# A change to a kernel

A Trainium2 kernel in Tile. Each change is traced through the code before it is run; then its result is given, and at the end why.

## The inputs

From the reference program:

~~~python
D_MODEL = 1024
BATCH = 1
SEQ = 512
DEPTH = 1
HEAD_DIM = 128
DN_HEADS = D_MODEL // 256
DN_WIDTH = DN_HEADS * HEAD_DIM
CONV_WIDTH = 4
CHUNK = 64
SWA_GROUPS = ((128, 1), (512, 4), (2048, 16))
N_GROUPS = 3
SWA_HEADS = D_MODEL // 256
SWA_WIDTH = SWA_HEADS * HEAD_DIM
ROPE_DIM = HEAD_DIM // 4
ROPE_THETA = 500000.0
N_BRANCHES = 2
EPS = 1e-6
NEG_INF = -1e30
IN_SIZES = (3 * DN_WIDTH, DN_WIDTH, DN_HEADS, DN_HEADS,
            N_GROUPS * SWA_WIDTH, N_GROUPS * SWA_WIDTH, N_GROUPS * SWA_WIDTH, SWA_WIDTH,
            N_BRANCHES * D_MODEL)
IN_COLS = sum(IN_SIZES)
DEPTH_2 = 2
N_MEM = 256
GRID_W = 64
Q_BLOCK = 128
NEG_INF_2 = -1e30
D_FF = 2816
MLA_HEADS = 8
MLA_Q_LORA = 256
MLA_KV_LORA = 128
MLA_NOPE = 64
MLA_ROPE = 32
MLA_QK = MLA_NOPE + MLA_ROPE
MLA_V = 64
ROPE_THETA_2 = 10000.0
SWA_HEADS_2 = 4
SWA_KV_HEADS = 2
SWA_GROUP = SWA_HEADS_2 // SWA_KV_HEADS
SWA_DH = 64
SWA_WINDOW = 128
NA_HEADS = 4
NA_DH = 64
NA_KR = 8
NA_KC = 16
MEM_HEADS = 4
def setup_inputs(seed=0):
    out = dict(first_inputs(seed))
    for name, value in second_inputs(seed + 1).items():
        if name != "x":
            out[name + "_2"] = value
    return out
def setup_inputs(seed=0):
    import zlib
    import numpy as np
    out = dict(_drawn_inputs(seed))
    spreads = {}
    factors = {'norm_w': 3.901,
     'dn_dt_bias': 8.0,
     'dn_norm_w': 5.719,
     'q_norm_w': 8.0,
     'k_norm_w': 8.0,
     'ffn1_norm_2': 4.515,
     'mla_q_norm_2': 6.844,
     'mla_kv_norm_2': 3.129,
     'mla_q_gain_2': 6.515,
     'mla_k_gain_2': 6.236,
     'swa_q_gain_2': 8.0,
     'swa_k_gain_2': 8.0,
     'swa_sink_2': 6.525,
     'na_q_gain_2': 8.0,
     'na_k_gain_2': 8.0,
     'mem_norm_x_2': 8.0,
     'mem_norm_m_2': 8.0,
     'mem_q_gain_2': 8.0,
     'mem_k_gain_2': 8.0,
     'ffn2_norm_2': 7.004}
    for name, (base, spread) in spreads.items():
        noise = np.random.default_rng([zlib.crc32(name.encode()), seed]).standard_normal(out[name].shape)
        drawn = base * np.exp(spread * noise) if base else spread * noise
        out[name] = __import__('jax').numpy.asarray(drawn.astype(out[name].dtype))
    for name, factor in factors.items():
        out[name] = (out[name] * factor).astype(out[name].dtype)
    return out
~~~

## The kernel

This version passes the check below. Parts that the changes do not touch are left out, as marked.

~~~python
from contextlib import ExitStack
import numpy as np
import concourse.bass as bass
import concourse.tile as tile
from concourse import mybir
F32 = mybir.dt.float32
F32R = mybir.dt.float32r
BF16 = mybir.dt.bfloat16
AF = mybir.ActivationFunctionType
OP = mybir.AluOpType
AX = mybir.AxisListType
T = 512
D = 1024
KD = D // 128
L2 = 2
FF = 2816
NFF = FF // 128
HFF = NFF // 2
EPS = 1e-6
NEG = -1e30
CH = 2176
def _cols(v, n):
    return np.ascontiguousarray(v.reshape(n, 128).T)
def _ktile(w):
    k, c = w.shape
    return np.ascontiguousarray(w.reshape(k // 128, 128, c).transpose(1, 0, 2)).reshape(128, -1)
def _chunks(w, width):
    return np.stack([_ktile(w[:, i:i + width]) for i in range(0, w.shape[1], width)])
class Packer:
    def __init__(self):
        self.parts, self.at, self.n = [], {}, 0
    def add(self, name, a):
        a = np.asarray(a, np.float32).reshape(128, -1)
        self.at[name] = (self.n, a.shape[1])
        self.parts.append(a)
        self.n += a.shape[1]
    def array(self):
        return np.ascontiguousarray(np.concatenate(self.parts, axis=1))
def _rows(v):
    v = np.asarray(v, np.float32).reshape(1, -1)
    return np.broadcast_to(v, (128, v.shape[1]))
def _rope_tables(theta):
    inv = np.float32(1) / (np.float32(theta) ** (np.arange(0, 32, 2, dtype=np.float32) / np.float32(32)))
    if theta == 500000.0:
        inv = np.float32(theta) ** (-np.arange(0, 32, 2, dtype=np.float32) / np.float32(32))
    ang = np.arange(T, dtype=np.float32)[:, None] * inv[None, :]
    return np.cos(ang).astype(np.float32), np.sin(ang).astype(np.float32)
# ... lines 48 to 63 left out
def _masks_inverse():
    a = np.arange(128)
    same = (a[:, None] // 64) == (a[None, :] // 64)
    parts = [np.where(same & (a[:, None] <= a[None, :]), 0.0, NEG)]
    for b in (1, 2, 4, 8, 16, 32):
        m = ((a[:, None] // (2 * b)) == (a[None, :] // (2 * b))) & (a[:, None] // b > a[None, :] // b)
        parts.append(np.where(m, -1.0, 0.0))
        if b == 1:
            parts.append(np.where(m.T, -1.0, 0.0))
    return np.stack(parts, 1).reshape(128, 1024)
MASKS = {"maskT": 0, "M1": 1, "M1T": 2, "M2": 3, "M4": 4, "M8": 5, "M16": 6, "M32": 7}
def _bias_swa():
    q = np.arange(128)[:, None, None]
    h = np.arange(4)[None, :, None]
    k = np.arange(384)[None, None, :] - 128
    dist = np.abs(q - k)
    slope = (2.0 ** (-2.0 * (h + 1))).astype(np.float32)
    return np.where(dist <= 128, -slope * dist.astype(np.float32), np.float32(NEG)).astype(np.float32).reshape(128, -1)
# ... lines 82 to 95 left out
def prep(I):
    I = {k: np.asarray(v) for k, v in I.items()}
    A = {}
# ... lines 99 to 125 left out
    p.add("alog", _rows(np.tile(I["dn_a_log"][0], 4)))
    p.add("dt", _rows(np.tile(I["dn_dt_bias"][0], 4)))
# ... lines 128 to 189 left out
    A = {k: np.ascontiguousarray(v, np.float32) for k, v in A.items()}
    return A, (P0.at, P1.at, P2.at)
class Prog:
    def __init__(self, ctx, tc, A, at, O):
        self.tc, self.nc, self.A, self.at, self.O = tc, tc.nc, A, at, O
        P = lambda n, b, **k: ctx.enter_context(tc.tile_pool(name=n, bufs=b, **k))
# ... lines 196 to 205 left out
        PS = bass.MemoryType.PSUM
        self.q_acc = P("acc", 3, space=PS)
        self.q_s = P("ss", 3, space=PS)
        self.q_t = P("st", 2, space=PS)
        self.due, self.clock, self.bg = [], 0, []
    def start(self):
        self.cst = self.const("cst", self.at[0])
        self.ident = self.c("ident")
        self.ones = self.c("ones")
        self.half = self.p_c.tile([128, 1], F32, name="half")
        self.nc.vector.memset(self.half, -0.5)
    def later(self, n, fn, *a):
        self.due.append((self.clock + n, len(self.due), fn, a))
    def tick(self, steps=1):
        self.clock += 1
        while True:
            run = [d for d in self.due if d[0] <= self.clock]
            if not run:
                break
            d = min(run, key=lambda d: d[0])
            self.due.remove(d)
            d[2](*d[3])
        for _ in range(steps):
            self.step()
    def step(self):
        while self.bg:
            try:
                next(self.bg[0])
                return True
            except StopIteration:
                self.bg.pop(0)
        return False
    def flush(self):
        while self.due:
            self.tick(0)
        while self.step():
            pass
    def const(self, name, at, tag=None):
        n = self.A[name].shape[1]
        t = self.p_c.tile([128, n], F32, name=name, tag=tag or name)
        self.nc.sync.dma_start(t, self.A[name])
        return t, at
    def c(self, name, src=None):
        t, at = src or self.cst
        o, n = at[name]
        return t[:, o:o + n]
    def b(self, dt=F32):
        return self.p_b.tile([128, 512], dt, name="b", tag="b")
    def p(self):
        return self.p_p.tile([128, 768], F32, name="p", tag="p")
    def pt(self):
        return self.p_pt.tile([128, 768], F32, name="pt", tag="pt")
    def x4(self, dt=F32R):
        return self.p_x.tile([128, 4, 512], dt, name="x", tag="x")
    def h(self, dt=F32):
        return self.p_h.tile([128, 4, 512], dt, name="h", tag="h")
    def acc(self):
        return self.q_acc.tile([128, 512], F32, name="acc", tag="acc")
    def ss(self):
        return self.q_s.tile([128, 512], F32, name="ss", tag="ss")
    def st(self):
        return self.q_t.tile([128, 512], F32, name="st", tag="st")
    def small(self, n=32):
        assert n <= 32
        return self.p_s.tile([128, 32], F32, name="s", tag="s", bufs=20)[:, :n]
    def chunk(self, ap, parts=1, low=None):
# ... lines 272 to 274 left out
        h = self.p_w.tile([128, CH], F32R, name="wh", tag="wh")
        l = self.p_w.tile([128, CH], F32R, name="wl", tag="wl")
        for o in range(0, n, CH // 2):
            m = min(CH // 2, n - o)
            r = self.p_raw.tile([128, CH // 2], F32, name="raw", tag="raw")
# ... lines 280 to 285 left out
        return h[:, :n], l[:, :n]
    def chunk3(self, ap, k, parts=1, low=None):
        h, l = self.chunk(ap, parts, low)
        return h.rearrange("p (k c) -> p k c", k=k), l.rearrange("p (k c) -> p k c", k=k)
    def split(self, src, hi, lo, scale=None):
        nc = self.nc
        if scale is None:
            nc.scalar.activation(hi, src, AF.Copy)
            nc.vector.tensor_tensor(lo, src, hi.bitcast(F32), op=OP.subtract)
        else:
            nc.scalar.activation(hi, src, AF.Copy, scale=scale)
            nc.vector.scalar_tensor_tensor(lo, src, scale, hi.bitcast(F32), op0=OP.mult, op1=OP.subtract)
    def gemm_f(self, ps, wh, wl, c0, c1, x, first=True, last=True):
        mm = self.nc.tensor.matmul
        n = len(x)
        for k, (xh, xl) in enumerate(x):
            a, b = wh[:, k, c0:c1], wl[:, k, c0:c1]
            mm(ps, a, xh, start=first and k == 0, stop=False)
            mm(ps, a, xl, start=False, stop=False)
            mm(ps, b, xh, start=False, stop=last and k == n - 1)
    def gemm_f2(self, pa, pb, wh, wl, c0, x, late=1):
        mm = self.nc.tensor.matmul
        n = len(x)
        for ks in (range(n - late), range(n - late, n)):
            for ps, c in ((pa, c0), (pb, c0 + 128)):
                for k in ks:
                    a, b = wh[:, k, c:c + 128], wl[:, k, c:c + 128]
                    mm(ps, a, x[k][0], start=k == 0, stop=False, skip_group_check=True)
                    mm(ps, a, x[k][1], start=False, stop=False, skip_group_check=True)
                    mm(ps, b, x[k][0], start=False, stop=k == n - 1, skip_group_check=True)
    def gemm_t(self, ps, x, sel, wh, wl, c0, c1, ks=None):
        mm = self.nc.tensor.matmul
        n = len(x)
        part = dict(skip_group_check=True) if ks else {}
        for k in ks or range(n):
            a, b = sel(x[k][0]), sel(x[k][1])
            mm(ps, a, wh[:, k, c0:c1], start=k == 0, stop=False, **part)
            mm(ps, a, wl[:, k, c0:c1], start=False, stop=False, **part)
            mm(ps, b, wh[:, k, c0:c1], start=False, stop=k == n - 1, **part)
    def turn(self, ps, src, n=4):
        for i in range(n):
            self.nc.tensor.transpose(ps[:, i * 128:(i + 1) * 128], src(i), self.ident)
    def rsqrt(self, out, ms, scale, eps=EPS):
        n = ms.shape[1]
        self.nc.vector.tensor_scalar(out, ms, scale, eps, op0=OP.mult, op1=OP.add)
        self.nc.gpsimd.tensor_tensor(out, out, self.half.to_broadcast([128, n]), op=OP.pow)
    def norm_split(self, xt, gain, out=None, n=T, parts_first=False):
        return Norm(self, xt, gain, out, n, parts_first)
    def col_sums(self, acc, sels):
        ps = self.st()
        for i, s in enumerate(sels):
            self.nc.tensor.matmul(ps[:, i:i + 1], s(acc), self.ones[:, 0:1], start=True, stop=True)
        return ps[:, :len(sels)]
    def row_ps(self, cols):
        ps = self.ss()
        for i in range(4):
            self.nc.tensor.matmul(ps[:, i * 128:(i + 1) * 128], cols[:, i:i + 1].to_broadcast([128, 128]),
                                  self.ident, start=True, stop=True)
        return ps
    def row(self, cols, R=None):
        ps = self.row_ps(cols)
        if R is None:
            R = self.p_r.tile([128, 512], F32, name="R", tag="R")
        self.nc.scalar.activation(R, ps, AF.Copy)
        return R
    def piped(self, items, lag=2):
        n = len(items)
        for i in range(n + lag + 1):
            for stage, j in ((1, i - lag), (0, i), (2, i - lag - 1)):
                if 0 <= j < n:
                    items[j][stage]()
            yield
    def pipe(self, items, lag=2, steps=1):
        for _ in self.piped(items, lag):
            self.tick(steps)
class Norm:
    def __init__(self, g, xt, gain, out=None, n=T, parts_first=False):
        self.g, self.acc, self.parts, self.n = g, None, [], n
        for k in range(KD):
            if out is None and k % 4 == 0:
                hi, lo = g.x4(), g.x4()
            xh, xl = out[k] if out else (hi[:, k % 4], lo[:, k % 4])
            g.split(xt(k), xh, xl, gain[:, k:k + 1])
            self.parts.append((xh, xl))
            if not parts_first:
                self.acc = self.add(self.acc, xt(k), None)
# ... lines 372 to 375 left out
    def add(self, acc, x, scale, engine=None):
        g, nc = self.g, self.g.nc
        sq = g.b()[:, :self.n]
        if scale is None:
            nc.scalar.activation(sq, x, AF.Square)
        else:
            nc.scalar.activation(sq, x, AF.Square, scale=scale)
        if acc is None:
            return sq
        (engine or nc.gpsimd).tensor_tensor(acc, acc, sq, op=OP.add)
        return acc
    def cols(self, extra=()):
        if self._rc is None:
            g = self.g
            sels = [nat(i) for i in range(self.n // 128)] + list(extra)
            self._rc = g.p_s.tile([128, 8], F32, name="rc", tag="rc", bufs=3)[:, :len(sels)]
            g.rsqrt(self._rc, g.col_sums(self.acc, sels), 1.0 / D)
        return self._rc
    def row(self):
        if self._R is None:
            self._R = self.g.row(self.cols())
        return self._R
def nat(i):
    return lambda t: t[:, i * 128:(i + 1) * 128]
def mod4(r):
    return lambda t: t[:, r:T:4]
def by_col(t):
    return t.rearrange("p (r c) -> p c r", r=8)
def bc(col, n):
    return col[:, :, None].to_broadcast([128, col.shape[1], n])
def tview(xt):
    return lambda k: xt[k // 4][:, k % 4]
def hs(h):
    return slice(h * 128, (h + 1) * 128)
def v3(t):
    return t.rearrange("p (h i) -> p h i", h=4)
def first_block(g):
    nc, A = g.nc, g.A
    xt = [g.h(), g.h()]
    X = tview(xt)
    g.start()
    nc.sync.dma_start(X(0), A["x"][0])
    wba = g.chunk3(A["w_ba"], 8)
    for k in range(1, KD):
        nc.sync.dma_start(X(k), A["x"][k])
    norm = g.norm_split(X, g.c("norm_w"), parts_first=True)
    nw = g.chunk3(A["w_qkv"][2], 8, 1, nc.gpsimd)
    x = norm.parts
    c1 = g.const("c1", g.at[1], tag="c12")
    C = lambda n: g.c(n, c1)
    cb = g.p_c.tile([128, 8, 128], BF16, name="cb", tag="cbt")
# ... lines 427 to 430 left out
    CB = lambda n: cb[:, MASKS[n]][:, None].to_broadcast([128, 4, 128])
    identb = g.p_c.tile([128, 128], BF16, name="identb")
    nc.vector.tensor_copy(identb, g.ident)
    psba = g.acc()
    g.gemm_f(psba, *wba, 0, 128, x)
    col = g.p_s.tile([128, 12, 16], F32, name="col", bufs=1)
    cv = lambda i: col[:, i]
# ... lines 438 to 440 left out
    def rates():
        rc = norm.cols([mod4(i) for i in range(4)])
        R = norm.row()
        ba = g.b()
        nc.vector.tensor_tensor(ba[:8], psba[:8], R[:8], op=OP.mult)
        g.later(1, rates2, ba)
    def rates2(ba):
        ps = g.st()
# ... lines 449 to 462 left out
    def decays():
        ps = g.st()
        nc.tensor.matmul(ps[:, 0:16], C("tri"), cv(GG), start=True, stop=True)
        nc.tensor.matmul(ps[:, 16:32], C("suf"), cv(GG), start=True, stop=True)
        nc.scalar.activation(col[:, EGC:EGC + 2].rearrange("p a b -> p (a b)"), ps[:, :32], AF.Exp)
        nc.vector.tensor_tensor(cv(FK), cv(EGC), cv(BETA), op=OP.mult)
    conv = C("conv").rearrange("p (m j) -> p m j", m=12)
    qkv, sums = {}, {}
    def conv_tile(ps, which, h):
# ... lines 472 to 479 left out
        o = qkv[which][:, h]
        nc.scalar.activation(o, y, AF.Silu)
        if which < 2:
            sq = g.b()
            nc.scalar.activation(sq, o, AF.Square)
            g.later(2, sum_tile, which, h, sq)
    def sum_tile(which, h, sq):
# ... lines 487 to 490 left out
        if h == 3:
            s = sums.pop(which)
            if which == 1:
                g.rsqrt(cv(RK), s[:, :16], 1.0)
                nc.vector.tensor_tensor(cv(RKB), cv(RK), cv(BETA), op=OP.mult)
                g.bg.append(keys())
            else:
                g.rsqrt(cv(RQ), s[:, :16], 128.0, EPS * 128.0)
    S = {}
    egl = g.p_s.tile([128, 4, 2, 4], F32, name="egl", bufs=1)
    dts = {}
    def keys():
# ... lines 503 to 505 left out
        for h in range(4):
# ... lines 507 to 511 left out
            nc.vector.tensor_tensor(k4[:, h], k4[:, h], psk, op=OP.mult)
            yield
        S["kbg"], S["kdec"] = g.h(), g.h()
        for p in range(4):
# ... lines 516 to 518 left out
            nc.vector.tensor_tensor(v3(S["kdec"][:, p]), v3(ps), bc(cp(EGS, p), 128), op=OP.mult)
            yield
    def values():
        S["vb"] = g.h()
        for p in range(4):
            ps = g.st()
            g.turn(ps, lambda h: qkv[2][:, h, hs(p)])
            nc.vector.tensor_tensor(v3(S["vb"][:, p]), v3(ps), bc(cp(BETA, p), 128), op=OP.mult)
            yield
    def decay(p):
        G = g.b()
        nc.gpsimd.tensor_tensor(v3(G), C("tri")[:, None].to_broadcast([128, 4, 128]), bc(cp(GG, p), 128), op=OP.mult)
        return G
    def between(p):
        G = decay(p)
        yield
        ps = g.ss()
        nc.tensor.matmul(ps, C("suf"), G, start=True, stop=False)
        nc.tensor.matmul(v3(ps), identb, CB("maskT"), start=False, stop=True)
        dts[p] = g.b()
        nc.scalar.activation(dts[p], ps, AF.Exp)
    def gram(name, p, rhs):
        if name not in S:
            S[name] = g.h()
        ps = g.ss()
        for h in range(4):
            nc.tensor.matmul(ps[:, hs(h)], qkv[1][:, h, hs(p)], rhs[:, h, hs(p)], start=True, stop=True)
        nc.vector.tensor_tensor(S[name][:, p], ps, dts[p], op=OP.mult)
    def key_grams():
        for p in range(4):
            yield from between(p)
            yield
            gram("N", p, S["kb"])
        S.pop("kb")
    def query_grams():
        S["qe"] = g.h()
        G = decay(0)
        for p in range(4):
            yield
            ps, eg = g.ss(), g.b()
            nc.tensor.matmul(ps, g.ones, G, start=True, stop=True)
            nc.scalar.activation(eg, ps, AF.Exp)
            nc.gpsimd.tensor_copy(egl[:, p], v3(eg)[:, :, 63:128:64].rearrange("p h c -> p c h"))
            nc.vector.tensor_tensor(S["qe"][:, :, hs(p)], qkv[0][:, :, hs(p)], v3(eg), op=OP.mult)
            if p < 3:
                G = decay(p + 1)
            yield
            gram("at", p, qkv[0])
            dts.pop(p)
        qkv.clear()
    for n, which in enumerate((1, 2, 0)):
        qkv[which] = g.h()
        for half in range(2):
            wh, wl = nw if n == 0 and half == 0 else g.chunk3(A["w_qkv"][which * 2 + half], 8, 1, nc.gpsimd)
            for j in range(2):
                ps = g.acc()
                g.gemm_f(ps, wh, wl, j * 128, j * 128 + 128, x)
                if n == 0 and half == 0 and j == 0:
                    rates()
                conv_tile(ps, which, half * 2 + j)
                g.tick(2 if n < 2 else 5)
        if which == 2:
            g.bg += [values(), key_grams()]
    while g.step():
        pass
    rc, R = norm.cols(), norm.row()
    g.bg.append(query_grams())
    idb = g.ident[:, None].to_broadcast([128, 4, 128])
    Ts, Us = {}, {}
    N4 = S.pop("N")
    T4 = g.h()
    for p in range(4):
        N = N4[:, p]
        Ts[p], Us[p] = T4[:, p], g.b()
        ps = g.st()
        g.turn(ps, lambda h: N[:, hs(h)])
        nc.vector.tensor_tensor(v3(Ts[p]), v3(ps), CB("M1"), op=OP.mult)
        nc.vector.tensor_tensor(v3(Ts[p]), v3(Ts[p]), idb, op=OP.add)
        nc.gpsimd.tensor_tensor(v3(Us[p]), v3(N), CB("M1T"), op=OP.mult)
        nc.gpsimd.tensor_tensor(v3(Us[p]), v3(Us[p]), idb, op=OP.add)
    Xs = {}
    def part(t, b, i):
        return t.rearrange("p (h n two b) -> p h n two b", h=4, two=2, b=b)[:, :, :, i]
    def packed(ps, b):
        return ps[:, :256].rearrange("p (h n b) -> p h n b", h=4, b=b)
    def inv_mm(ps, lhsT, rhs):
        for h in range(4):
            nc.tensor.matmul(ps[:, h], lhsT[:, hs(h)], rhs[:, h], start=True, stop=True)
    def inv_x(p, b):
        ps = packed(g.ss(), b)
        inv_mm(ps, N4[:, p], part(Ts[p], b, 0))
        Xs[p] = g.p()[:, :512]
        nc.gpsimd.memset(Xs[p], 0.0)
        m = cb[:, MASKS[f"M{b}"]].rearrange("p (n two b) -> p n two b", two=2, b=b)[:, :, 0]
        nc.vector.tensor_tensor(part(Xs[p], b, 0), ps, m[:, None].to_broadcast([128, 4, 64 // b, b]), op=OP.mult)
    def inv_tu(p, b):
        X = Xs.pop(p)
        if b < 32:
            pst = packed(g.acc(), b)
            inv_mm(pst, Us[p], part(X, b, 0))
            t = part(Ts[p], b, 0)
            nc.vector.tensor_tensor(t, t, pst, op=OP.add)
        psu = packed(g.st(), b)
        u = part(Us[p], b, 1)
        inv_mm(psu, X, u)
        nc.vector.tensor_tensor(u, u, psu, op=OP.add)
    seq = [(b, p) for b in (2, 4, 8, 16, 32) for p in range(4)]
    for i in range(len(seq) + 2):
        if i < len(seq):
            inv_x(seq[i][1], seq[i][0])
        if i >= 2:
            inv_tu(seq[i - 2][1], seq[i - 2][0])
        g.tick()
    g.flush()
    nw4 = g.h()
    for p in range(4):
        ps = g.ss()
        for h in range(4):
            nc.tensor.matmul(ps[:, hs(h)], S["kbg"][:, p, hs(h)], Us[p][:, hs(h)], start=True, stop=True)
        nc.scalar.activation(nw4[:, p], ps, AF.Copy, scale=-1.0)
    S.pop("kbg")
    z4, dnT = g.h(), g.h()
    dng = C("dng")
    def scan():
        St = None
        for p in range(4):
            U = Us.pop(p)
            psv = g.ss()
            for h in range(4):
                nc.tensor.matmul(psv[:, hs(h)], U[:, hs(h)], S["vb"][:, p, hs(h)], start=h == 0, stop=False, skip_group_check=True)
            pso = g.st()
            vn = g.pt()[:, :512]
            for c in range(2):
                r = slice(c * 64, c * 64 + 64)
                tk = slice(p * 128 + c * 64, p * 128 + c * 64 + 64)
                hc = lambda h: slice(h * 128 + c * 64, h * 128 + c * 64 + 64)
                first, last = p == 0 and c == 0, p == 3 and c == 1
                if not first:
                    for h in range(4):
                        nc.tensor.matmul(psv[r, hs(h)], nw4[:, p, hc(h)], St[:, hs(h)], start=False, stop=True, skip_group_check=True)
                nc.scalar.activation(vn[r], psv[r], AF.Copy)
                if not last:
                    Sn = g.p()[:, :512]
                    if not first:
                        nc.gpsimd.tensor_tensor(v3(Sn), v3(St), bc(egl[:, p, c], 128), op=OP.mult)
                if not first:
                    for h in range(4):
                        nc.tensor.matmul(pso[r, hs(h)], S["qe"][:, h, tk], St[:, hs(h)], start=h == 0, stop=False, skip_group_check=True)
                yield
                if not last:
                    pss = g.ss()
                    for h in range(4):
                        nc.tensor.matmul(pss[:, hs(h)], S["kdec"][r, p, hs(h)], vn[r, hs(h)], start=True, stop=True)
                    if first:
                        nc.vector.tensor_copy(Sn, pss)
                    else:
                        nc.vector.tensor_tensor(Sn, Sn, pss, op=OP.add)
                    St = Sn
                for h in range(4):
                    nc.tensor.matmul(pso[r, hs(h)], S["at"][r, p, hc(h)], vn[r, hs(h)], start=first and h == 0, stop=True, skip_group_check=True)
                yield
            sq = g.b()
            nc.scalar.activation(sq, pso, AF.Square)
            ms, f = g.small(8), g.small(4)
            rq = cp(RQ, p)
            nc.vector.reduce_sum(ms[:, 0:4], v3(sq), axis=AX.X)
            nc.vector.tensor_tensor(ms[:, 4:8], rq, rq, op=OP.mult)
            nc.vector.tensor_tensor(ms[:, 0:4], ms[:, 0:4], ms[:, 4:8], op=OP.mult)
            g.rsqrt(f, ms[:, 0:4], 1.0 / 128)
            nc.vector.tensor_tensor(f, f, rq, op=OP.mult)
            o = g.b()
            nc.vector.tensor_tensor(v3(o), v3(pso), bc(f, 128), op=OP.mult)
            nc.gpsimd.tensor_tensor(o, o, z4[:, p], op=OP.mult)
            g.later(4, finish, p, o)
    def finish(p, o):
        ps = g.st()
        g.turn(ps, lambda h: o[:, hs(h)])
        nc.scalar.activation(dnT[:, :, hs(p)], v3(ps), AF.Copy)
    for half in range(2):
        wh, wl = g.chunk3(A["w_dnz"][half], 8)
        for p in range(4):
            ps = g.acc()
            g.gemm_t(ps[:, :256], x, nat(p), wh, wl, 0, 256)
            z = z4[:, p, half * 256:half * 256 + 256]
            nc.scalar.activation(z, ps[:, :256], AF.Silu, scale=rc[:, p:p + 1])
            zv = z.rearrange("p (h d) -> p h d", h=2)
            nc.gpsimd.tensor_tensor(zv, zv, dng[:, None].to_broadcast([128, 2, 128]), op=OP.mult)
            if half == 0 and p == 0:
                g.bg.append(scan())
            g.tick()
    zs4 = g.h()
    for half in range(2):
        wh, wl = g.chunk3(A["w_swz"][half], 8)
        for j in range(2):
            ps = g.acc()
            g.gemm_f(ps, wh, wl, hs(j).start, hs(j).stop, x)
            z = zs4[:, half * 2 + j]
            nc.vector.tensor_tensor(z, ps, R, op=OP.mult)
            nc.scalar.activation(z, z, AF.Silu)
            g.tick(2)
    swT = g.h()
    def attn_first(hd, q4, k4, v4):
        sc = 128 ** -0.5
        mask = C("mask")
        pso = g.ss()
        for r in range(4):
            s0, s1 = g.ss(), g.ss()
            nc.tensor.matmul(s0, q4[:, 0, hs(r)], k4[:, 0], start=True, stop=True)
            for i in (1, 2):
                nc.tensor.matmul(s1[:, hs(i - 1)], q4[:, i, hs(r)], k4[:, i, hs(r)], start=True, stop=True)
            P = g.p()
            m = g.small(6)
            nc.vector.tensor_tensor_reduce(P[:, :512], s0, mask[:, (3 - r) * 128:(7 - r) * 128], -sc, 3e38, OP.add, OP.min, m[:, 0:1])
            nc.vector.tensor_tensor_reduce(P[:, 512:], s1[:, :256], mask[:, 896:1152], -sc, m[:, 0:1], OP.add, OP.min, m[:, 1:2])
            nc.scalar.activation(P, P, AF.Exp, scale=-1.0, bias=m[:, 1:2], accum_out=m[:, 2:3])
            nc.vector.reciprocal(m[:, 3:4], m[:, 2:3])
            nc.vector.tensor_scalar(P, P, m[:, 3:4], None, op0=OP.mult)
            yield
            t0, t1 = g.st(), g.st()
            PT = g.pt()
            g.turn(t0, lambda i: P[:, hs(i)])
            g.turn(t1, lambda i: P[:, hs(4 + i)], 2)
            nc.scalar.activation(PT[:, :512], t0, AF.Copy)
            nc.vector.tensor_copy(PT[:, 512:], t1[:, :256])
            yield
            for i in range(6):
                v = v4[:, i, 0:128] if i < 4 else v4[:, r, hs(i - 3)]
                nc.tensor.matmul(pso[:, hs(r)], v, PT[:, hs(i)], start=i == 0, stop=i == 5)
        nat_r = lambda t: t.rearrange("p (l r) -> p r l", r=4)
        nc.vector.tensor_tensor(nat_r(swT[:, hd]), pso.rearrange("p (r l) -> p r l", r=4), nat_r(zs4[:, hd]), op=OP.mult)
        yield
    gain = {0: C("qg").rearrange("p (g d) -> p g d", g=3), 1: C("kg").rearrange("p (g d) -> p g d", g=3)}
    cos, sin = C("cos").rearrange("p (r d) -> p r d", r=4), C("sin").rearrange("p (r d) -> p r d", r=4)
    heads = {}
    def prepare(ys, blocks, qk):
        n = len(qk)
        ms, f = g.small(4 * n), g.small(4 * n)
        y4 = lambda t: t.rearrange("p (r b d) -> p r b d", r=2, b=2)
        for i in range(2):
            y = y4(ys[i])[:, :, qk[0]:qk[-1] + 1]
            sv = y4(g.b())[:, :, :n]
            nc.scalar.activation(sv, y, AF.Square)
            nc.vector.reduce_sum(ms[:, i * 2 * n:(i + 1) * 2 * n].rearrange("p (r b) -> p r b", r=2), sv, axis=AX.X)
        g.rsqrt(f, ms, 1.0 / 128)
        for r in range(4):
            for jj, j in enumerate(qk):
# ... lines 765 to 776 left out
    def place(ys, blocks, qk):
        for j in qk:
            hd, i = blocks[j]
            ps = g.st()
            g.turn(ps, lambda r: ys[r // 2].rearrange("p (r b d) -> p r b d", r=2, b=2)[:, r % 2, j])
            nc.scalar.activation(heads[hd][i // 3][:, i % 3], ps, AF.Copy)
    for ci in range(18):
        wh, wl = g.chunk3(A["w_swa"][ci], 8)
        blocks = [divmod(2 * ci + j, 9) for j in range(2)]
        for hd, i in blocks:
# ... lines 787 to 790 left out
        for r in range(4):
            ps = g.acc()
            g.gemm_t(ps[:, :256], x, mod4(r), wh, wl, 0, 256)
            if qk:
                c = slice(qk[0] * 128, qk[-1] * 128 + 128)
                y = ys[r // 2].rearrange("p (r n) -> p r n", r=2)[:, r % 2]
                nc.scalar.activation(y[:, c], ps[:, c], AF.Copy, scale=rc[:, 4 + r:5 + r])
            for j, (hd, i) in enumerate(blocks):
                if i >= 6:
                    nc.scalar.activation(heads[hd][2][:, r, hs(i - 6)], ps[:, hs(j)], AF.Copy, scale=rc[:, 4 + r:5 + r])
            g.tick()
        if qk:
            prepare(ys, blocks, qk)
            g.later(4, place, ys, blocks, qk)
        for hd, i in blocks:
            if i == 8:
                g.bg.append(attn_first(hd, *heads[hd]))
    parts = {}
    def branch(i, src):
        hi, lo = g.h(F32R), g.h(F32R)
        for k in range(4):
            g.split(src[:, k], hi[:, k], lo[:, k])
        parts[i] = [(hi[:, k], lo[:, k]) for k in range(4)]
    sig = []
    for m in range(8):
        wh, wl = g.chunk3(A["w_gate"][m], 8)
        for j in range(2):
            ps = g.acc()
            g.gemm_f(ps, wh, wl, j * 128, j * 128 + 128, x)
            k = 2 * m + j
            if k % 4 == 0:
                sig.append(g.h())
            s = sig[k // 4][:, k % 4]
            nc.vector.tensor_tensor(s, ps, R, op=OP.mult)
# ... lines 825 to 827 left out
            if k == 13:
                branch(1, swT)
            g.tick(2)
    g.flush()
    merged = []
    for half in range(2):
        wd = g.chunk3(A["w_bdn"][half], 4)
        ws = g.chunk3(A["w_bsw"][half], 4)
        for j in range(4):
            m = half * 4 + j
            pd, pw = g.acc(), g.ss()
            g.gemm_f(pd, *wd, j * 128, j * 128 + 128, parts[0])
            g.gemm_f(pw, *ws, j * 128, j * 128 + 128, parts[1])
            a, b = g.b(), g.b()
            nc.vector.tensor_tensor(a, pd, sig[m // 4][:, m % 4], op=OP.mult)
# ... lines 843 to 847 left out
            g.split(a, mh, ml)
            merged.append((mh, ml))
    xt = [g.h(), g.h()]
    X = tview(xt)
    for k in range(KD):
        nc.sync.dma_start(X(k), A["x"][k])
    for m in range(4):
        wh, wl = g.chunk3(A["w_out"][m], 8)
        pa, pb = g.acc(), g.acc()
        g.gemm_f2(pa, pb, wh, wl, 0, merged, 2 if m == 0 else 1)
        for j, ps in enumerate((pa, pb)):
# ... lines 859 to 861 left out
def ffn(g, name, l, xt, x, row):
    nc, A = g.nc, g.A
    X = tview(xt)
    wa, wb = A[f"{name}_a{l}"], A[f"{name}_b{l}"]
    for half in range(2):
        hh, hl = [g.h(F32R) for _ in range(3)], [g.h(F32R) for _ in range(3)]
        hv = [(hh[f // 4][:, f % 4], hl[f // 4][:, f % 4]) for f in range(HFF)]
        for f in range(HFF):
            wh, wl = g.chunk3(wa[half * HFF + f], 8)
            pg, pu = g.acc(), g.acc()
            g.gemm_f2(pg, pu, wh, wl, 0, x) if half == 0 and f == 0 else (
                g.gemm_f(pg, wh, wl, 0, 128, x), g.gemm_f(pu, wh, wl, 128, 256, x))
            R = row()
            s, t = g.b(), g.b()
            nc.vector.tensor_tensor(s, pg, R, op=OP.mult)
            nc.scalar.activation(s, s, AF.Silu)
            nc.vector.tensor_tensor(t, pu, R, op=OP.mult)
            nc.vector.tensor_tensor(t, t, s, op=OP.mult)
            g.split(t, *hv[f])
            g.tick()
        for d in range(KD):
            wh, wl = g.chunk3(wb[half * KD + d], HFF)
            ps = g.ss()
            g.gemm_f(ps, wh, wl, 0, 128, hv)
            nc.vector.scalar_tensor_tensor(X(d), ps, 0.5, X(d), op0=OP.mult, op1=OP.add)
            g.tick()
class Attn:
    def __init__(self, g, nh, d, qT, kT, v, o, window=None, bias=None, sink=None, done=None, by_head=False, per=1):
        self.g, self.nh, self.d, self.qT, self.kT, self.v, self.o = g, nh, d, qT, kT, v, o
        self.window, self.bias, self.sink, self.done, self.by_head = window, bias, sink, done, by_head
        self.st, self.per, self.step = {}, per, nh // per
    def items(self):
        order = [(h, i) for h in range(self.nh) for i in range(4)] if self.by_head else [(i, h) for i in range(4) for h in range(self.nh // self.per)]
        return [tuple((lambda f, a=a, b=b: (lambda: f(a, b)))(f) for f in (self.scores, self.turn, self.values)) for a, b in order]
    def tile_head(self, a, b):
        return (b, a) if self.by_head else (a, b)
    def scores(self, a, b):
# ... lines 899 to 908 left out
        for j in range(per):
            sj = s[:, j * w:(j + 1) * w]
            q, k = self.qT(h + j * self.step, i), self.kT(h + j * self.step)
            if isinstance(q, tuple):
                k = [t[:, lo * 128:hi * 128] for t in k]
# ... lines 914 to 918 left out
        P = g.p()
        mx, l = (m[:, o + b:o + b + (per - 1) * self.step + 1:self.step] for o in (0, n_in))
        if self.bt:
            nc.vector.tensor_tensor_reduce(P[:, :w], s, self.bt(h, lo, hi), -1.0,
# ... lines 923 to 930 left out
    def turn(self, a, b):
        g, nc = self.g, self.g.nc
        i, h = self.tile_head(a, b)
        lo, hi = self.window(i)
        n = (hi - lo) * self.per
        P = self.st.pop((a, b))
        t = g.st()
        g.turn(t, lambda k: P[:, hs(k)], n)
        PT = g.pt()
        if self.per > 1:
            nc.vector.tensor_copy(PT[:, :n * 128], t[:, :n * 128])
        else:
            nc.scalar.activation(PT[:, :n * 128], t[:, :n * 128], AF.Copy)
        self.st[a, b] = PT
    def values(self, a, b):
# ... lines 946 to 949 left out
        PT = self.st.pop((a, b))
# ... lines 951 to 953 left out
        for j in range(self.per):
            c, hj = (b + j * self.step) * d, h + j * self.step
            for k in range(n):
                nc.tensor.matmul(self.pso[:, c:c + d], PT[:, hs(j * n + k)], self.v(lo + k, hj), start=k == 0, stop=k == n - 1)
# ... lines 958 to 972 left out
def near(i):
    return max(i - 1, 0), min(i + 2, 4)
def head_norm(g, z, nh, d):
    nc = g.nc
    sq = g.b()[:, :nh * d]
    zv, sv = z.rearrange("p (h d) -> p h d", h=nh), sq.rearrange("p (h d) -> p h d", h=nh)
    m = g.small(2 * nh)
    nc.scalar.activation(sq, z, AF.Square)
    nc.vector.reduce_sum(m[:, :nh], sv, axis=AX.X)
    g.rsqrt(m[:, nh:2 * nh], m[:, :nh], 1.0 / d)
    nc.vector.tensor_tensor(zv, zv, bc(m[:, nh:2 * nh], d), op=OP.mult)
def gain_col(g, name, l, scale):
    t = g.small(1)
    g.nc.vector.scalar_tensor_tensor(t, g.c(f"{name}qg{l}"), scale, g.c(f"{name}kg{l}"), op0=OP.mult, op1=OP.mult)
    return t
def rope_tables(g, c2, l, s, tab):
    gain = g.c(f"mla{s}r{l}")
    nc = g.nc
    cos = g.c("cos", c2).rearrange("p (i d) -> p i d", i=4)
    sin = g.c("sin", c2).rearrange("p (i d) -> p i d", i=4)
    nc.gpsimd.tensor_tensor(tab[:, 0], cos, gain[:, None].to_broadcast([128, 4, 32]), op=OP.mult)
    nc.gpsimd.tensor_tensor(tab[:, 1, :, 0:16], sin[:, :, 0:16], gain[:, None, 16:32].to_broadcast([128, 4, 16]), op=OP.mult)
    nc.gpsimd.tensor_tensor(tab[:, 1, :, 16:32], sin[:, :, 16:32], gain[:, None, 0:16].to_broadcast([128, 4, 16]), op=OP.mult)
    return tab
def rope(g, y, tab, i, nh):
    nc = g.nc
    tv = g.b()[:, :nh * 32].rearrange("p (h d) -> p h d", h=nh)
    co = tab[:, 0, i:i + 1].to_broadcast([128, nh, 32])
    nc.gpsimd.tensor_tensor(tv[..., 0:16], y[..., 16:32], tab[:, 1, i:i + 1, 0:16].to_broadcast([128, nh, 16]), op=OP.mult)
    nc.gpsimd.tensor_tensor(tv[..., 16:32], y[..., 0:16], tab[:, 1, i:i + 1, 16:32].to_broadcast([128, nh, 16]), op=OP.mult)
    nc.gpsimd.tensor_tensor(y, y, co, op=OP.mult)
    nc.gpsimd.tensor_tensor(y, y, tv, op=OP.add)
class MemKV:
    def __init__(self, g, l):
        nc, A = g.nc, g.A
# ... lines 1008 to 1010 left out
        def X(k):
            if k % 2 == 0:
                self.raw = g.b()
                nc.sync.dma_start(self.raw, A["mem"][:, k * 256:(k + 2) * 256])
            return self.raw[:, (k % 2) * 256:(k % 2) * 256 + 256]
# ... lines 1016 to 1019 left out
    def project(self, kv):
        g, nc, z = self.g, self.g.nc, self.v if kv else self.k
        wh, wl = g.chunk3(g.A[f"memkv{self.l}"][kv], 8)
        for i in range(2):
            ps = g.acc()
            g.gemm_t(ps[:, :256], self.norm.parts, nat(i), wh, wl, 0, 256)
            nc.scalar.activation(z[:, i * 256:(i + 1) * 256], ps[:, :256], AF.Copy, scale=self.norm.cols()[:, i:i + 1])
            g.tick()
        if kv == 0:
            head_norm(g, z, 8, 64)
            g.later(4, self.turn)
    def turn(self):
        g = self.g
        ps = g.st()
        g.turn(ps, lambda n: self.k[:, (n % 2) * 256 + (n // 2) * 128:(n % 2) * 256 + (n // 2) * 128 + 128])
        self.kT = g.b(F32R), g.b(F32R)
        g.split(ps, *self.kT)
def mixer(g, l, xt, c2):
    nc, A = g.nc, g.A
    X = tview(xt)
# ... lines 1040 to 1045 left out
    def latent(k, ps, gain):
        sq = g.b()
        nc.scalar.activation(sq, ps, AF.Square)
        g.split(ps, chi[:, k], clo[:, k], gain)
        sqs.append(sq)
    wh, wl = g.chunk3(A[f"mixq{l}"], 8)
    pa, pb = g.acc(), g.acc()
    g.gemm_f2(pa, pb, wh, wl, 0, x)
# ... lines 1054 to 1056 left out
    nc.gpsimd.tensor_tensor(sqs[0], sqs[0], sqs[1], op=OP.add)
    wh, wl = g.chunk3(A[f"mixkv{l}"], 8)
    ps = g.acc()
    g.gemm_f(ps, wh, wl, 0, 128, x)
    latent(2, ps, g.c(f"mlakv{l}"))
    rc = g.p_s.tile([128, 8], F32, name="rc", tag="rc", bufs=3)
    ps = g.st()
    for i in range(8):
        nc.tensor.matmul(ps[:, i:i + 1], nat(i % 4)(norm.acc if i < 4 else accc), g.ones[:, 0:1], start=True, stop=True)
    g.rsqrt(rc, ps[:, :8], 1.0 / D)
    fc = g.p_s.tile([128, 8], F32, name="fc", tag="fc", bufs=1)
    def latent_norms():
        ps = g.st()
        for i in range(4):
            nc.tensor.matmul(ps[:, i:i + 1], nat(i)(sqs[0]), g.ones[:, 0:1], start=True, stop=True)
        for i in range(4):
            nc.tensor.matmul(ps[:, 4 + i:5 + i], nat(i)(sqs[2]), g.ones[:, 0:1], start=True, stop=True)
        r2 = g.small(4)
        nc.vector.tensor_tensor(r2, rc[:, 0:4], rc[:, 0:4], op=OP.mult)
# ... lines 1076 to 1081 left out
    kr = g.p_s.tile([128, 4, 32], F32, name="kr", tag="kr", bufs=1)
    zs = g.h()
    nw = g.chunk3(A[f"mixA{l}"][0], 8)
    for c in range(2):
        wh, wl = nw
        for i in range(4):
            if i == 1:
                nw = g.chunk3(*((A[f"mixA{l}"][1], 8) if c == 0 else (A[f"mixN{l}"][0], 8)))
            ps = g.acc()[:, :272]
            g.gemm_t(ps, x, nat(i), wh, wl, 0, 272)
            if c == 0:
                nc.scalar.activation(kr[:, i], ps[:, :32], AF.Copy, scale=rc[:, i:i + 1])
                nc.scalar.activation(zs[:, i, :240], ps[:, 32:], AF.Copy, scale=rc[:, i:i + 1])
            else:
                nc.scalar.activation(zs[:, i, 240:], ps, AF.Copy, scale=rc[:, i:i + 1])
                head_norm(g, zs[:, i, :384], 6, 64)
            if c == 0 and i == 1:
                latent_norms()
            g.tick()
    def turned(z, c, hi, lo, gain=None):
        ps = g.st()
        g.turn(ps, lambda i: z[:, i, hs(c)])
        g.split(ps, hi, lo, gain)
# ... lines 1105 to 1112 left out
    def turns_now():
        nonlocal turns
        for n, t in enumerate(turns):
            g.later(1 + n, group_turn, *t)
        turns = None
    def group(o, i, c0, c1, k0, perm):
        n = (c1 - c0) // 128
        m, sq = g.small(2), g.b()
        nc.scalar.activation(sq[:, :c1 - c0], o[:, i, c0:c1], AF.Square, accum_out=m[:, 0:1])
        g.rsqrt(m[:, 1:2], m[:, 0:1], 1.0 / (c1 - c0))
        nc.vector.tensor_scalar(o[:, i, c0:c1], o[:, i, c0:c1], m[:, 1:2], None, op0=OP.mult)
        if turns is None:
            g.later(3, group_turn, o, i, c0, n, k0, perm)
        else:
            turns.append((o, i, c0, n, k0, perm))
    def group_turn(o, i, c0, n, k0, perm):
        if k0 // 4 not in oh:
            oh[k0 // 4], ol[k0 // 4] = g.h(F32R), g.h(F32R)
        ps, y = g.st(), g.b()
# ... lines 1132 to 1143 left out
    half = lambda t, hb: t[hb * 64:hb * 64 + 64]
# ... lines 1145 to 1147 left out
    def swa_bias(j):
        return lambda h, lo, hi: swab[:, h, (lo - j + 1) * 128:(hi - j + 1) * 128]
# ... lines 1150 to 1153 left out
    tabs = g.p_c.tile([128, 2, 2, 4, 32], F32, name="tabs", tag="cbt")
# ... lines 1155 to 1158 left out
    def na_tile(c, j, y):
        ps = g.st()
        g.turn(ps, lambda i: y[:, hs(i)])
        k = 2 * c + j
        dst = zn[:, :, hs(k)] if c < 2 else znv[:, :, hs(j)]
        nc.vector.tensor_tensor(dst, v3(ps), bc(rc[:, 4:8], 128), op=OP.mult)
        if k == 3:
            for i in range(4):
                head_norm(g, zn[:, i], 8, 64)
    for c in range(3):
        wh, wl = nw
# ... lines 1170 to 1183 left out
    def vpart(i, hh):
        return zs[:, i, 256:] if hh else znv[:, i, 256:]
    def heads_out(y, dst, i, q):
        ps = g.st()
        for h in range(4):
            nc.tensor.transpose(ps[:96, hs(h)], y[:, h * 96:(h + 1) * 96], g.ident)
        if q:
            nc.scalar.activation(dst[:96, i], ps[:96], AF.Copy, scale=qcol[:96])
        else:
            nc.vector.tensor_copy(dst[:96, i], ps[:96])
    h4 = lambda t: t.rearrange("p (h d) -> p h d", h=4)
    kk = g.p_s.tile([128, 4, 32], F32, name="kk", tag="kk", bufs=1)
# ... lines 1196 to 1205 left out
        ps = g.acc()
# ... lines 1207 to 1220 left out
        ps = g.acc()
# ... lines 1222 to 1225 left out
        ps = g.acc()
# ... lines 1227 to 1236 left out
    def mla_prep(items):
        for f, hh, i in items:
            f(hh, i)
            yield
    def na_bias(j):
        lo, hi = near(j)
        t = [g.b()[:, :384] for h in range(4)]
        for h in range(4):
            nc.sync.dma_start(t[h][:, :(hi - lo) * 128], A[f"nab{l}"][j][:, h, (lo - j + 1) * 128:(hi - j + 1) * 128])
        return lambda h, lo, hi: t[h][:, :(hi - lo) * 128]
    g.bg.append(mla_prep([(f, 0, i) for i in range(4) for f in (queries, keys)] + [(queries, 1, i) for i in range(4)]))
# ... lines 1248 to 1261 left out
    def rest():
        yield from mla_prep([(keys, 1, i) for i in range(4)])
        turns_now()
# ... lines 1265 to 1281 left out
        wh, wl = g.chunk3(A[f"mixo{l}"][m], 8)
        pa, pb = g.acc(), g.acc()
        g.gemm_f2(pa, pb, wh, wl, 0, x, 4 if m == 0 else 1)
        for j, ps in enumerate((pa, pb)):
            nc.vector.tensor_tensor(X(2 * m + j), X(2 * m + j), ps, op=OP.add)
    return mem
def memory(g, l, xt, mem):
    nc, A = g.nc, g.A
    X = tview(xt)
    norm = g.norm_split(X, g.c(f"mem_norm_x{l}"))
    wh, wl = g.chunk3(A[f"memq{l}"][0], 8)
    qT = g.h(F32R)
    gq = gain_col(g, "mem", l, 0.125)
    def place(i, z):
        ps = g.st()
        g.turn(ps, lambda hp: z[:, hs(hp)], 2)
        g.split(ps[:, :256].rearrange("p (k t) -> p k t", k=2), qT[:, :2, hs(i)], qT[:, 2:, hs(i)], gq)
    def query(i, ps):
        z = g.b()[:, :256]
        nc.scalar.activation(z, ps[:, :256], AF.Copy, scale=norm.cols()[:, i:i + 1])
        head_norm(g, z, 4, 64)
        g.later(2, place, i, z)
# ... lines 1304 to 1310 left out
    half = lambda t, hb: t[hb * 64:hb * 64 + 64]
# ... lines 1312 to 1314 left out
    def turned(i):
        ps = g.st()
        g.turn(ps, lambda c: o[:, i, hs(c)], 2)
        kv = ps[:, :256].rearrange("p (k t) -> p k t", k=2)
        g.split(kv, hi[:, 0:2, hs(i)], lo[:, 0:2, hs(i)])
        if i == 1:
            g.bg.append(out(0))
    def out(hf):
        if not w:
            w["o"] = g.chunk3(A[f"memo{l}"], 2)
        c = slice(hf * 256, hf * 256 + 256)
        parts = [(hi[:, k, c], lo[:, k, c]) for k in range(2)]
        for k in range(KD):
            ps = g.acc()[:, :256]
            g.gemm_f(ps, *w["o"], k * 128, k * 128 + 128, parts)
            nc.vector.tensor_tensor(X(k)[:, c], X(k)[:, c], ps, op=OP.add)
            yield
# ... lines 1332 to 1335 left out
    ps = g.ss()
# ... lines 1337 to 1343 left out
def second_block(g, xt):
    nc = g.nc
    X = tview(xt)
# ... lines 1347 to 1349 left out
    for l in range(L2):
# ... lines 1351 to 1356 left out
        if l + 1 < L2:
            gg = g.p_s.tile([128, 8], F32, name="gg", tag="gg", bufs=1)
# ... lines 1359 to 1392 left out
def body(tc, A, at, O):
    with ExitStack() as ctx:
        g = Prog(ctx, tc, A, at, O)
        second_block(g, first_block(g))
def kernel(**inputs):
# ... lines 1398 to 1402 left out
    A = {k[3:]: nc.dram_tensor(k, v.shape, mybir.dt.from_np(v.dtype), kind="ExternalInput").ap() for k, v in arrays.items()}
    O = {"out": nc.dram_tensor("out_0", (KD, 128, T), F32, kind="ExternalOutput").ap()}
# ... lines 1405 to 1410 left out
~~~

## The check

Each version is built for the chip and then run in the instruction-level simulator with its race detector on. The run must end, and the outputs must be finite and agree with the reference within bounds. A version can fail by a data race, a semaphore race, a deadlock, NaN or inf, wrong values, a read of memory that it has not written, or a refusal by the build. The simulator fills memory that was never written with NaN and refuses most reads of bytes that still belong to an earlier tile. Tile gives a tile its slot at its first write; tiles of one tag take their slots in the order in which the code first writes them, while other ready work may be reordered; a deadlock over slots is found when the kernel is built.

## Change 1, to the kernel above

~~~diff
--- before.py
+++ after.py
@@ -588,6 +588,7 @@
     N4 = S.pop("N")
     T4 = g.h()
     for p in range(4):
+        g.step()
         N = N4[:, p]
         Ts[p], Us[p] = T4[:, p], g.b()
         ps = g.st()
@@ -596,6 +597,7 @@
         nc.vector.tensor_tensor(v3(Ts[p]), v3(Ts[p]), idb, op=OP.add)
         nc.gpsimd.tensor_tensor(v3(Us[p]), v3(N), CB("M1T"), op=OP.mult)
         nc.gpsimd.tensor_tensor(v3(Us[p]), v3(Us[p]), idb, op=OP.add)
+        g.step()
     Xs = {}
     def part(t, b, i):
         return t.rearrange("p (h n two b) -> p h n two b", h=4, two=2, b=b)[:, :, :, i]
@@ -622,13 +624,27 @@
         u = part(Us[p], b, 1)
         inv_mm(psu, X, u)
         nc.vector.tensor_tensor(u, u, psu, op=OP.add)
-    seq = [(b, p) for b in (2, 4, 8, 16, 32) for p in range(4)]
-    for i in range(len(seq) + 2):
-        if i < len(seq):
-            inv_x(seq[i][1], seq[i][0])
-        if i >= 2:
-            inv_tu(seq[i - 2][1], seq[i - 2][0])
-        g.tick()
+    def inverse():
+        seq = [(b, p) for b in (2, 4, 8, 16, 32) for p in range(4)]
+        for i in range(len(seq) + 2):
+            if i < len(seq):
+                inv_x(seq[i][1], seq[i][0])
+            if i >= 2:
+                inv_tu(seq[i - 2][1], seq[i - 2][0])
+            yield
+    while g.step():
+        pass
+    g.bg.append(inverse())
+    zs4 = g.h()
+    for half in range(2):
+        wh, wl = g.chunk3(A["w_swz"][half], 8)
+        for j in range(2):
+            ps = g.acc()
+            g.gemm_f(ps, wh, wl, hs(j).start, hs(j).stop, x)
+            z = zs4[:, half * 2 + j]
+            nc.vector.tensor_tensor(z, ps, R, op=OP.mult)
+            nc.scalar.activation(z, z, AF.Silu)
+            g.tick(5)
     g.flush()
     nw4 = g.h()
     for p in range(4):
@@ -694,28 +710,18 @@
         ps = g.st()
         g.turn(ps, lambda h: o[:, hs(h)])
         nc.scalar.activation(dnT[:, :, hs(p)], v3(ps), AF.Copy)
-    for half in range(2):
-        wh, wl = g.chunk3(A["w_dnz"][half], 8)
-        for p in range(4):
+    wz = [g.chunk3(A["w_dnz"][half], 8) for half in range(2)]
+    g.bg.append(scan())
+    for p in range(4):
+        for half in range(2):
             ps = g.acc()
-            g.gemm_t(ps[:, :256], x, nat(p), wh, wl, 0, 256)
+            g.gemm_t(ps[:, :256], x, nat(p), *wz[half], 0, 256)
             z = z4[:, p, half * 256:half * 256 + 256]
             nc.scalar.activation(z, ps[:, :256], AF.Silu, scale=rc[:, p:p + 1])
             zv = z.rearrange("p (h d) -> p h d", h=2)
             nc.gpsimd.tensor_tensor(zv, zv, dng[:, None].to_broadcast([128, 2, 128]), op=OP.mult)
-            if half == 0 and p == 0:
-                g.bg.append(scan())
-            g.tick()
-    zs4 = g.h()
-    for half in range(2):
-        wh, wl = g.chunk3(A["w_swz"][half], 8)
-        for j in range(2):
-            ps = g.acc()
-            g.gemm_f(ps, wh, wl, hs(j).start, hs(j).stop, x)
-            z = zs4[:, half * 2 + j]
-            nc.vector.tensor_tensor(z, ps, R, op=OP.mult)
-            nc.scalar.activation(z, z, AF.Silu)
             g.tick(2)
+    g.flush()
     swT = g.h()
     def attn_first(hd, q4, k4, v4):
         sc = 128 ** -0.5
~~~

### Trace

1. Hunks in order.
 - Us/Ts loop: two added `g.step()` per trip advance `query_grams` (tags b, ss, h).
 - Inverse: `seq` moves into generator `inverse()`; `while g.step()` drains the background first.
 - `zs4`: its `g.h()` and the `w_swz` gemm loop move before `nw4`; it uses tags wh/wl, acc, h, and `g.tick(5)`.
 - dnz: both weight chunks are held in `wz`, loops swap to p outer, `scan()` is queued before the loop, `g.tick(2)` per trip.
 - The old `zs4` block goes; a `g.flush()` is added before `swT`.

2. Steps in the Us loop. `g.bg` holds only `query_grams`, because `while g.step(): pass` emptied it just before the append. The generator yields twice per p. Eight calls (p=0: 1,2; p=1: 3,4; p=2: 5,6; p=3: 7,8) reach the yield after `eg` of p=3. The ninth, in the new `while`, does `gram("at", 3, ...)`, `dts.pop(3)` and `qkv.clear()`. Are all its inputs written? `qkv`, `dts` and `GG` were traced by `values`, `key_grams` and earlier work, all drained. `N4 = S.pop("N")` is not an input of it. `egl` and `S["qe"]` are complete before `scan`. Closed.

3. Can tag b run out? The last `sum_tile` (which=0, h=3) is queued two ticks ahead; the loop's own `g.tick(5)` supplies one, so one `sq` stays alive until the next tick, which now follows the whole of `query_grams`.
 Old peak there: 4 `dts` + 4 `Us` + 1 `sq` = 9.
 New: after call 2, 4 dts + Us[0] + sq + eg + G = 8. After call 4, 3 dts + 2 Us + sq + eg + G = 8. After call 6, 2+3+1+2 = 8. After call 8, 1+4+1+1 = 7.
 An outgoing G overlapping eg adds at most one, its reader being an earlier matmul on the tensor queue. The need does not exceed the old 9.

4. Tag st has two slots. If `sums` holds an st tile across `sum_tile` calls (those lines are left out), it is held through the Us loop, as it was before, leaving one slot for `g.turn`. `query_grams` takes only ss, so the longer hold adds no st user. In the first `g.tick(5)` the due list runs before `self.step()`, so `sum_tile` and the RQ `rsqrt` precede the first st request of `inv_tu`. Closed by the order inside `tick`.

5. Inverse as a generator. There are 22 trips: inv_x at i=0..19, inv_tu at i=2..21. Four `g.tick(5)` give 20 steps; `g.flush()` runs the rest before `nw4` reads `Us[p]`. First trip: inv_x(0,2) reads `Ts[0]`, written in the Us loop. Trip 2: inv_x(2,2), then inv_tu(0,2). Trip 4: inv_x(0,4) reads `Ts[0]` two trips after its update. This order equals the old one, and `p` and `b` are arguments or generator locals, so the outer `half`/`j` loops do not disturb them. At most three X tiles are live, as before.

6. Tag acc, 3 slots: a zs gemm finishes its `ps`, vector reads it into `z`, and only then does the tick call `inv_tu`, whose `pst` is consumed within the call. No acc tile is held across a step. Different tiles sit in different banks, and the start=True matmuls of `inv_mm` that share one tile's bank are each closed by stop=True before the next starts, so no open group is cleared by another.

7. Tag h. The size is left out, but old `query_grams` overlapped the inverse and needed qkv[0], qkv[1], kbg, kdec, vb, N, T4, qe, at live together: 9.
 - `zs4` is first written after `qkv.clear()`: kbg, kdec, vb, qe, at, N, T4, zs4 = 8.
 - `nw4`: N and T4 have had their last reads, giving 7.
 - z4 and dnT, with kbg dead: kdec, vb, qe, at, nw4, zs4, z4, dnT = 8.
 - `swT` after the flush: kdec, vb, qe, at, nw4 and z4 have had their last access traced, so the live set shrinks.
 Every awaited reader is earlier in the code, so no cycle forms.

8. Two weight chunks. `wz` holds two wh and two wl tiles of 8·256 = 2048 columns, under CH = 2176. Are two slots there? The merge part alternates `*wd` and `*ws` over j, so the passing code already needs two live at once. Nothing in `scan` requests a chunk; the next, `w_swa[0]`, comes after the final p=3 gemms. Closed.

9. Does `scan` read `z4` before it is written? The tail reads `z4[:, p]` after four yields per p, so tail p falls in step 4(p+1)+1: steps 5, 9, 13, 17.
 Steps supplied: 2 per (p, half), 4 per p. Tail 0 is in the tick after (1,0), when both halves of z4[:,0] are traced. Tail 1, step 9, is after (2,0). Tail 2, step 13, is after (3,0). Tail 3, step 17, comes in `g.flush()` after all 16. The write precedes the read each time, so Tile records the dependency.
 Other reads: `nw4`, `vb`, `kdec`, `at`, `qe`, `egl` are complete beforehand.

10. Deferred `finish`. Does the new flush leave one behind? `flush` first drains due, then steps; tail 3 runs in the second part and queues `finish(3, o)` four ticks ahead, so it survives. It runs on the fourth tick of `ci = 0`, before that iteration's `prepare`, holding one b tile (`o`) when the four `Us` are already gone. dnT is next read by `branch(0, ...)`, whose line is left out, but the visible `branch(1, swT)` sits at k == 13 of the gate loop, long after `ci = 0`; `branch` needs dnT only there. The ticks of 17 more `ci` trips lie between.

11. st during scan: `pso` holds one slot and `finish` takes the other inside a single tick. Tail p reads pso(p) before pso(p+1) is first written, and attention, which also wants st, cannot start now until scan is drained. Tag ss: `psv` plus a transient `pss`, two of three. St/Sn in tag p and `vn` in pt have no attention rival either.

12. New names and operands: `R`, `rc` and `x` exist before the moved zs loop; `zs4` is defined before `attn_first` reads it; `dng` is above. `*wz[half]` expands to wh, wl in `gemm_t`'s argument order. Engines and operand memories are those of the old instructions: gpsimd still touches only SBUF (z4, egl, o), never PSUM, which the Trainium skill's PSUM page says it cannot reach.

13. Weighing. No read precedes its writer, no tag's visible need exceeds one the passing code already imposes, and the drain calls finish the inverse before `nw4`. The riskiest access is the scan tail's `z4[:, p]`, closed by the 2-steps-per-half count against four yields per p; next is the longer-held `sq`, closed by the count in step 3. The forecast is a pass, with the remaining doubt in unseen pool sizes.

Verdict before the run: it passes the check (chance of passing: 88 in 100).

### Result

The version passed the check.

## Why change 1 passed

A near version read memory that it had not written, or went out of bounds:

~~~text
RuntimeError: Attempt to read data for sbuf tensor h_1549 (id: 152) accessed memory that's potentially conflicting with
  - h_914 (line 261, 
~~~

From that version to this one:

~~~diff
--- before.py
+++ after.py
@@ -711,15 +711,14 @@
         g.turn(ps, lambda h: o[:, hs(h)])
         nc.scalar.activation(dnT[:, :, hs(p)], v3(ps), AF.Copy)
-    for half in range(2):
-        wh, wl = g.chunk3(A["w_dnz"][half], 8)
-        for p in range(4):
+    wz = [g.chunk3(A["w_dnz"][half], 8) for half in range(2)]
+    g.bg.append(scan())
+    for p in range(4):
+        for half in range(2):
             ps = g.acc()
-            g.gemm_t(ps[:, :256], x, nat(p), wh, wl, 0, 256)
+            g.gemm_t(ps[:, :256], x, nat(p), *wz[half], 0, 256)
             z = z4[:, p, half * 256:half * 256 + 256]
             nc.scalar.activation(z, ps[:, :256], AF.Silu, scale=rc[:, p:p + 1])
             zv = z.rearrange("p (h d) -> p h d", h=2)
             nc.gpsimd.tensor_tensor(zv, zv, dng[:, None].to_broadcast([128, 2, 128]), op=OP.mult)
-            if half == 0 and p == 0:
-                g.bg.append(scan())
             g.tick(2)
     g.flush()
~~~

The change could most easily have broken at the `scan` tail, `nc.gpsimd.tensor_tensor(o, o, z4[:, p], op=OP.mult)`, which reads all 512 columns of `z4[:, p]`.

`scan` yields four times per `p`, so tails 0 to 3 run in steps 5, 9, 13 and 17. With `g.tick(2)` and `for p in range(4):` outside `for half in range(2):`, step 5 falls in the tick after p=1, half=0. Steps 9 and 13 fall after p=2 and p=3, half=0, and step 17 in `g.flush()`. Both halves of the row are always written first.

The near version kept `half` outside and still used `g.tick(2)`. Step 5 then came after half 0, p=2, before columns 256 to 511 of `z4[:, 0]` had a writer. Tail 1, step 9, came after half 1, p=0, with `z4[:, 1]` half filled too.

The message reports a read of `h_1549` that may conflict with the earlier `h_914`. The message does not name `z4`, but `z4` is the only tile of tag h whose writes the repair moves from after a read to before it, so `h_1549` is `z4`: its slot was bound by its first write and still held older bytes elsewhere.

The original kernel had the same half-outer loop, but its one-step `g.tick()` put tail 0 after half 1, p=0. The deciding rule, no read before the write, comes from the check and the message.

The trace in hindsight. The forecast was right. Step 9 decided it: it ran the tails at steps 5, 9, 13 and 17 against four steps per `p`, which is the order the near version lacked. Step 13 also named that access as the riskiest. Step 3's counts are cautious: `eg` has had its last read by the end of its call. Step 4 depends on the left-out `sum_tile`, and steps 3 and 7 on pool sizes that are not printed, so those steps compare with the needs of the passing code. The result settles that the b, h, st and weight slots suffice in this build. It settles nothing about a chip, where this version was not run.

To carry over. When a background generator gets more steps per tick, recount at which loop trip each of its reads falls, and check that every column read has been written by then; here the loop order decided it.
